# A change to a kernel

A Trainium2 kernel in Tile. Each change is traced through the code before it is run; then its result is given, and at the end why.

## The inputs

From the reference program:

~~~python
D_MODEL = 1024
BATCH = 1
SEQ = 512
DEPTH = 1
PLE_DIM = 256
N_HEADS = 8
HEAD_DIM = 64
N_KV_HEADS = 2
HEADS_PER_GROUP = N_HEADS // N_KV_HEADS
L_CMP = 32
D_STRIDE = 16
CMP_HIDDEN = 256
L_SLC = 64
N_SEL = 16
WINDOW = 512
Q_BLOCK = 128
N_BUCKETS = 32
MAX_EXACT = N_BUCKETS // 2
MAX_DISTANCE = 128
D_CONV = D_MODEL // 2
CONV_WIDTH = 31
D_FF = 2816
FFN_CONV_WIDTH = 3
EPS = 1e-6
NEG = -1e30
FORCE = 1e4
N_CONV_IN = 2 * D_CONV
N_Q = N_HEADS * HEAD_DIM
N_KV = 6 * N_KV_HEADS * HEAD_DIM
N_NSA_GATE = 3 * N_HEADS
N_MERGE = 2 * D_MODEL
N_IN = N_CONV_IN + N_Q + N_KV + N_NSA_GATE + N_MERGE
kernel_name = "hybrid_conformer_nsa_gated_block"
_first_inputs = setup_inputs
_narrow_inputs = setup_inputs
~~~

The reference program's inputs, by name, type and shape:

~~~text
x: float32 [1, 512, 1024]
p: float32 [1, 1, 512, 256]
rel_bias: float32 [32, 8]
norm_mix: float32 [1, 1024]
w_in: float32 [1, 1024, 4376]
conv_dw_w: float32 [1, 31, 512]
conv_dw_b: float32 [1, 512]
conv_ln_g: float32 [1, 512]
conv_ln_b: float32 [1, 512]
w_conv_out: float32 [1, 512, 1024]
cmp_pe_k: float32 [1, 32, 64]
cmp_pe_v: float32 [1, 32, 64]
w_ck1: float32 [1, 2048, 256]
w_ck2: float32 [1, 256, 64]
w_cv1: float32 [1, 2048, 256]
w_cv2: float32 [1, 256, 64]
w_attn_out: float32 [1, 512, 1024]
w_out: float32 [1, 1024, 1024]
norm_ffn: float32 [1, 1024]
w_up: float32 [1, 1024, 5632]
ffn_dw_w: float32 [1, 3, 5632]
ffn_dw_b: float32 [1, 5632]
w_down: float32 [1, 2816, 1024]
norm_ple: float32 [1, 1024]
w_ple_gate: float32 [1, 1024, 1024]
w_ple: float32 [1, 256, 1024]
norm_final: float32 [1024]
~~~

## The kernel

This version passes the check below. Parts that the changes do not touch are left out, as marked.

~~~python
import math
from contextlib import ExitStack
import numpy as np
import concourse.bass as bass
import concourse.tile as tile
from concourse import mybir
from concourse._compat import with_exitstack
F32 = mybir.dt.float32
F32R = mybir.dt.float32r
AF = mybir.ActivationFunctionType
ALU = mybir.AluOpType
AX = mybir.AxisListType
P = 128
S = 512
D = 1024
NT = S // P
KC = D // P
NH = 8
DH = 64
NG = 2
HPG = 4
NCMP = 31
L_CMP = 32
D_CONV = 512
CONV_W = 31
D_FF = 2816
NF = D_FF // P
PLE = 256
EPS = 1e-6
BIG = 1e30
ACT_SCALED = ((2,), (0,), (0, 1), (0, 1, 2))
N_BEFORE = 21
LATE = 2
PARTS = 2
X_AT = 6
CMP_AT = 9
Z_NAMES = "01cv2kKA3BCD"
SCORE_AT = {1: ((0, 1, 2, 3),), 2: ((0, 1), (2, 3)), 3: ((0, 1), (2,), (3,)), 4: ((0, 1), (2,), (3,), ())}
SCALE_AT = {1: ((0, 1, 2, 3),), 2: ((0, 1, 2, 3), ()), 3: ((0, 1), (2, 3), ()), 4: ((0, 2), (1, 3), (), ())}
CAT_WAIT = 1
TAPS_Z = (0.63, 0.63, 0.63, 0.63, 0.63, 0.63, 0.63, 0.63, 0.63, 0.63, 0.63, 0.71, 0.63, 0.63, 0.63, 0.63, 0.72, 0.72, 0.64, 0.7, 0.7, 0.7, 0.7, 0.7)
TAIL = (0, 0.41, 0.03, 0.41, 0.72, 0.86, 0.86, 0.72, 0.34, 0.36, 1.24, 0.86, 1.0, 0.86, 0.86, 0.86, 0.86, 0.86)
FILL = (2.0, 2.08, 2.08, 2.08, 2.08, 1.76, 1.8, 2.08, 1.29, 2.42, 2.42, 2.42, 2.42, 2.05, 2.09, 2.29, 1.86, 2.09)
N_STEPS = (1, 2, 3, 4)
ORDER = [(t, g, b) for t in (3, 2, 1, 0) for g in range(NG) for b in range(2)]
TAPS = (0.53, 0.94, 0.94, 0.94, 0.94, 0.9, 0.9, 0.9, 0.9, 2.1, 1.57, 2.63, 2.1, 0.7, 0.7, 0.7, 0.7, 0.74)
WARM = 3
WJ = 528
VL = 656
C_U = 0
C_Q = 1024
C_KV = 1536
C_NG = 2304
C_MG = 2328
def _t5_bucket(n):
    n = np.maximum(n, 0)
    nf = np.maximum(n, 16).astype(np.float32)
    large = 16 + (np.log(nf / np.float32(16)) / np.float32(math.log(8.0)) * np.float32(16)).astype(np.int32)
    return np.where(n < 16, n, np.minimum(large, 31))
def _constants():
    i = np.arange(VL)
    dist = 511 - i
    neg_onehot = np.zeros((33, VL), np.float32)
    bucket = np.where(dist >= 0, _t5_bucket(dist), 32)
    neg_onehot[bucket, i] = -1.0
    ident = np.eye(P, dtype=np.float32)
    cmask = (np.arange(P)[:, None] >= 16 * np.arange(8)[None, :] + 31).astype(np.float32)
    return neg_onehot, np.ascontiguousarray(np.concatenate([ident, cmask], axis=1))
@with_exitstack
def block_kernel(ctx: ExitStack, tc: tile.TileContext, x, p, rel_bias, norm_mix, w_in, conv_dw_w, conv_dw_b,
# ... lines 71 to 74 left out
    pool = lambda name, bufs, **kw: ctx.enter_context(tc.tile_pool(name=name, bufs=bufs, **kw))
    cst = pool("cst", 1)
    sb = pool("sb", 1)
    psum = pool("psum", 1, space=bass.MemoryType.PSUM)
    dram = pool("dram", 1, space=bass.MemoryType.DRAM)
    PHASE_TAGS = (("A", "B", "VV", "W", "accX", "aT", "oT"),
                  ("x2", "hf", "ppT", "ple", "tt", "second", "gain"))
    phases = [tc.tile_pool(name=name, bufs=1, reuse_waits="tile") for name in ("mixers", "channels")]
    phase = [phases[0].__enter__(), None]
    def next_phase():
        phases[0].__exit__(None, None, None)
        phase[:] = None, ctx.enter_context(phases[1])
    ctx.enter_context(tc.manual_schedule())
    def ps(shape=(P, 512)):
        return psum.tile(list(shape), F32, name="ps", tag="ps", bufs=8)
    def work(name, shape, dtype=F32, tag=None, bufs=1):
        tag = tag or name
        home = next((p_ for p_, tags in zip(phase, PHASE_TAGS) if tag in tags), sb)
        return home.tile(list(shape), dtype, name=name, tag=tag, bufs=bufs)
    def f32(ap):
        return ap.bitcast(F32)
    def hi_of(dst, src, scale=1.0):
        nc.scalar.activation(dst, src, AF.Copy, scale=scale)
    def lo_of(dst, src, hi, engine=nc.vector):
        engine.tensor_tensor(dst, src, f32(hi), op=ALU.subtract)
    def cols(w, k0, nk, c0, n):
        return w[k0 * P:(k0 + nk) * P, c0:c0 + n].rearrange("(k p) n -> p k n", p=P)
    def mm_w(o, hl, j, cs, a_hi, a_lo, start, stop):
        nc.tensor.matmul(o, hl[:, 0, j, cs], a_hi, start=start, stop=False)
        nc.tensor.matmul(o, hl[:, 0, j, cs], a_lo, start=False, stop=False)
        nc.tensor.matmul(o, hl[:, 1, j, cs], a_hi, start=False, stop=stop)
    def mm_block(o, hl, j0, a, start):
        for k in range(4):
            nc.tensor.matmul(o, hl[:, 0, j0 + k, :], a[:, 0, k, :], start=start and k == 0, stop=False, skip_group_check=True)
            nc.tensor.matmul(o, hl[:, 0, j0 + k, :], a[:, 1, k, :], start=False, stop=False, skip_group_check=True)
            nc.tensor.matmul(o, hl[:, 1, j0 + k, :], a[:, 0, k, :], start=False, stop=k == 3, skip_group_check=True)
    def mm_a(o, a_hi, a_lo, w_hi, w_lo, start, stop):
        nc.tensor.matmul(o, a_hi, w_hi, start=start, stop=False)
        nc.tensor.matmul(o, a_hi, w_lo, start=False, stop=False)
        nc.tensor.matmul(o, a_lo, w_hi, start=False, stop=stop)
    pieces = []
    def z_piece(c0):
        pieces.append((("z", c0), [cols(w_in, 0, KC, c0, P)], KC, P, "whl"))
    def cmp_piece(kv, q):
        pieces.append((("cmp", kv, q), [cols((w_ck1, w_cv1)[kv], 4 * q, 4, 0, 256)], 4, 256, None))
    ple = {}
    def rows_pieces(name, w, ks):
        for n in range(2):
            for i in range(0, len(ks), 2):
                nk = len(ks[i:i + 2])
                pieces.append(((name, n, ks[i]), [cols(w, ks[i], nk, 512 * n, 512)], nk, 512, "whl"))
    def ple_piece(n):
        pieces.append((("ple", n), [cols(w_ple, 0, 2, 512 * n, 512)], 2, 512, "whl"))
    def glu_pieces(c):
        return [C_U + D_CONV + c * P, C_U + c * P]
# ... lines 130 to 132 left out
    Z_ORDER = [c0 for name in Z_NAMES for c0 in by_name[name]] + [C_MG + m * P for m in range(16)]
    CMP_AFTER = CMP_AT
# ... lines 135 to 138 left out
    MIX_ORDER = tuple((name, m2) for name in ("co", "ao") for m2 in range(4))
    for name, m2 in MIX_ORDER:
        w = w_conv_out if name == "co" else w_attn_out
        pieces.append(((name, m2), [cols(w, 0, 4, 256 * m2, 256)], 4, 256, "whl"))
    rows_pieces("out", w_out, list(range(KC)))
    def up_raw(f):
        pieces.append((("11raw", f), [cols(w_up, 0, KC, f * P, P)], KC, P, "first"))
        pieces.append((("22raw", f), [cols(w_up, 0, KC, (NF + f) * P, P)], KC, P, "second"))
    def up_sums(*names):
        for name, f in names:
            pieces.append(((name, f), None, 4 if name == "22" else KC, P, "add" if name in ("a", "b") else "sum"))
    FFN_GROUPS = ((0, 7), (7, 14), (14, NF))
    DOWN_IN = {f1 + 1: (f0, f1) for f0, f1 in FFN_GROUPS if f1 < NF}
    up_raw(0)
    up_sums(("a", 0), ("b", 0))
    up_raw(1)
    ple_piece(0)
    up_sums(("11", 0), ("11", 1), ("t12", 0), ("a", 1), ("t12", 1), ("b", 1), ("t34", 0), ("22", 0))
    for f in range(1, NF):
        if f + 1 < NF:
            up_raw(f + 1)
            up_sums(("a", f + 1), ("b", f + 1))
        if f + 2 < NF:
            up_sums(("11", f + 1))
        if f in DOWN_IN:
            f0, f1 = DOWN_IN[f]
            rows_pieces("down%d" % f0, w_down, list(range(f0, f1)))
        up_sums(("t34", f))
        if f + 2 < NF:
            up_sums(("t12", f + 1))
        if f + 2 == NF:
            up_sums(("11", f + 1))
        up_sums(("22", f))
        if f + 2 == NF:
            up_sums(("t12", f + 1))
    rows_pieces("down%d" % FFN_GROUPS[-1][0], w_down, list(range(*FFN_GROUPS[-1])))
    ple_piece(1)
    rows_pieces("gate", w_ple_gate, list(range(KC)))
    CUT = 4
    class Stream:
        limit, parts = CUT, 1
        adds = 2
        dmas = cuts = taken = raws = wholes = seconds = hls = call = 0
        def __init__(self):
            self.raw, self.hl, self.asked, self.stages = {}, {}, {}, []
            self.block, self.sums = {}, {}
        def pump(self, force=False, most=9):
            most += self.cuts
            while self.stages:
                self.work()
            while self.cuts < min(self.dmas, most) and (force or self.asked[self.cuts] < self.call):
                i = self.cuts
                key, _, a, b, tag = pieces[i]
                if tag in ("first", "second"):
                    self.blocks(key[1], self.raw[i], tag)
                elif tag == "add":
                    if self.stages or not self.adds:
                        break
                    self.adds -= 1
                    self.add(*key)
                elif tag == "sum":
                    src, at = self.sums[key]
                    if self.hls >= self.limit or self.call < at:
                        break
                    hl = work("whl", (P, 2, a, b), F32R, tag="whl", bufs=CUT)
                    self.hl[i] = hl
                    self.cut(hl, src, a)
                    self.hls += 1
                    self.seconds -= key[0] == "22"
                    self.raws -= key[0] == "11"
                elif tag is not None:
                    if tag == "whl" and self.hls >= self.limit:
                        break
                    hl = work("whl", (P, 2, a, b), F32R, tag=tag, bufs=CUT if tag == "whl" else 1)
                    self.hl[i] = hl
                    self.cut(hl, self.raw[i], a)
                    self.hls += tag == "whl"
                    self.raws -= key != ("ple", 0)
                self.cuts += 1
            while self.dmas < len(pieces):
                i = self.dmas
                key, srcs, a, b, tag = pieces[i]
                if tag in ("sum", "add"):
                    self.asked[i] = self.call
                    self.dmas += 1
                    continue
                if key == ("ple", 0):
                    ple[0] = work("ple", (P, NT, 512))
                    raw = ple[0][:, 2:4, :]
                else:
                    n, home, most = self.raws, "wraw", 2
                    if tag is None:
                        n, home = self.wholes, "pT"
                    elif tag == "second":
                        n, home = self.seconds, "second"
                        if key[1] > 2:
                            home, most = "pT" if key[1] % 2 else "second", 3
                    if n == most:
                        break
                    raw = work("wraw", (P, a, b), tag=home, bufs=2)
                    self.raws += tag not in (None, "second")
                c = 0
                for src in srcs:
                    n = src.shape[-1]
                    nc.sync.dma_start(raw[:, :, c:c + n], src)
                    c += n
                self.raw[i], self.asked[i] = raw, self.call
                self.seconds += tag == "second"
                self.wholes += tag is None
                self.dmas += 1
            self.call += 1
        def blocks(self, f, raw, tag):
            for name, j in zip(("11", "21") if tag == "first" else ("12", "22"), (0, 4)):
                self.block[name, f] = raw[:, j:j + 4]
            if tag == "first":
                self.sums["11", f] = raw, self.call
            else:
                self.sums["22", f] = raw[:, 4:8], self.call
        def add(self, name, f):
            to = work("tt", (P, KC, P), tag="tt", bufs=3)
            at = lambda name: self.block[name, f]
            sub = lambda to, x_, y_: nc.gpsimd.tensor_tensor(to, x_, y_, op=ALU.subtract)
            if name == "a":
                t1, t2 = to[:, 0:4], to[:, 4:8]
                self.block["t2", f] = t2
                sub(t1, at("12"), at("11"))
                sub(t2, at("22"), t1)
                self.sums["t12", f] = to, self.call + 1
            else:
                sub(to[:, 4:8], at("21"), at("t2"))
                sub(to[:, 0:4], at("22"), at("12"))
                self.sums["t34", f] = to, self.call + 1
        def cut(self, hl, raw, a, engine=nc.vector):
            n = self.parts
            ks = [slice(a * j // n, a * (j + 1) // n) for j in range(n)]
            for j in range(n + 1):
                def stage(j=j):
                    if j < n:
                        hi_of(hl[:, 0, ks[j]], raw[:, ks[j]])
                    if j:
                        lo_of(hl[:, 1, ks[j - 1]], raw[:, ks[j - 1]], hl[:, 0, ks[j - 1]], engine)
                self.stages.append(stage)
            self.work()
        def work(self):
            if self.stages:
                self.stages.pop(0)()
        def take(self, *key):
            while pieces[self.taken][4] in ("first", "second", "add"):
                self.taken += 1
            i = self.taken
            assert pieces[i][0] == key, (pieces[i][0], key)
            if i >= self.cuts - 2:
                while self.stages:
                    self.work()
            self.taken += 1
            for _ in range(9):
                if self.cuts <= i:
                    self.pump(force=True)
                    while self.stages:
                        self.work()
            return self.hl[i] if pieces[i][4] is not None else self.raw[i]
        def done(self):
            self.hls -= 1
        def done_raw(self):
            self.wholes -= 1
    st = Stream()
    x_rows = x.rearrange("(t p) d -> t p d", p=P)
    xt = []
    def load_x(t):
        xt.append(work("xin", (P, D), tag="act", bufs=8))
        nc.sync.dma_start(xt[t], x_rows[t])
    def load_gain(g):
        gb = work("gain", (P, D), tag="gain") if phase[1] else work("gain", (P, D), tag="oT", bufs=2)
        nc.sync.dma_start(gb, bass.AP(tensor=g.tensor, offset=g.offset, ap=[[0, P], [1, D]]))
        return gb[:, 0:512], gb[:, 512:D]
    VNG = ((0, 3), (3, 3), (6, 2))
    vraw = work("vraw", (P, KC, 280), tag="B", bufs=2)
    def load_vng(k0, nk):
        nc.sync.dma_start(vraw[:, k0:k0 + nk, 0:P], cols(w_in, k0, nk, C_KV + 3 * P, P))
        nc.sync.dma_start(vraw[:, k0:k0 + nk, P:280], cols(w_in, k0, nk, C_KV + 5 * P, P + 24))
# ... lines 319 to 321 left out
    ci = cst.tile([P, P + 8], F32, name="ci")
# ... lines 323 to 330 left out
    load_x(3)
    st.pump()
    sg = cst.tile([P, NT, 3 * NH], F32, name="sg")
    mhalf = cst.tile([P, 1], F32, name="mhalf")
    nc.gpsimd.memset(mhalf, -0.5)
    ones = work("ones", (1, P), tag="sc", bufs=2)
    nc.gpsimd.memset(ones, 1.0)
    gain = [ps(), ps()]
    for n in range(2):
# ... lines 340 to 344 left out
    class Norm:
        def __init__(self, row, gain):
            self.row, self.gain = row, gain
            self.ss = work("ss", (P, 3), tag="ss", bufs=8)
        def half(self, n):
            return self.row[:, n * 512:(n + 1) * 512]
        def square_sum(self, i, n):
            junk = work("junk", (P, 512), tag="tmp", bufs=3)
            nc.scalar.activation(junk, self.half(n), AF.Square, scale=D ** -0.5, accum_out=self.ss[:, i:i + 1])
        def first(self):
            self.square_sum(0, 0)
            nc.gpsimd.tensor_scalar(self.ss[:, 1:2], self.ss[:, 0:1], EPS, None, op0=ALU.add)
        def second(self):
            self.square_sum(2, 1)
            self.finish()
        def finish(self):
            ss = self.ss
            self.rs = work("rstd", (P, 1), tag="rstd", bufs=4)
            nc.gpsimd.tensor_tensor(self.rs, ss[:, 2:3], ss[:, 1:2], op=ALU.add)
            nc.gpsimd.tensor_tensor(self.rs, self.rs, mhalf, op=ALU.pow)
        def rows(self, halves=False):
            if halves:
                self.h = [work("hhalf", (P, 512), tag="S", bufs=8) for _ in range(2)]
            else:
                h = work("hrow", (P, 2, 512), tag="pT", bufs=2)
                self.h = [h[:, n] for n in range(2)]
            for n in range(2):
                nc.vector.scalar_tensor_tensor(self.h[n], self.half(n), self.rs, self.gain[n],
                                               op0=ALU.mult, op1=ALU.mult)
        def to_T(self, hT, t):
            for n in range(2):
                pt = ps((P, 4, P))
                for k in range(4):
                    nc.tensor.transpose(pt[:, k, :], self.h[n][:, k * P:(k + 1) * P], ident)
                ks, ts = slice(4 * n, 4 * n + 4), slice(t * P, (t + 1) * P)
                hi_of(hT[:, 0, ks, ts], pt)
                lo_of(hT[:, 1, ks, ts], pt, hT[:, 0, ks, ts])
    def vec_rows(name, parts):
        R = sum(a.shape[0] for a in parts)
# ... lines 384 to 388 left out
        v = cst.tile([P, R], F32, name=name)
        def turn():
            pt = ps((P, P))
            nc.tensor.transpose(pt[:, :R], nat[:R, :], ident[:R, :R])
            nc.vector.tensor_copy(v, pt[:, :R])
# ... lines 394 to 396 left out
    VV = work("VV", (P, NT, 2 * NG, 2, DH), F32R, tag="VV")
    vng_w, vng_o = [], {}
    def vng_cut(i, engine):
        k0, nk = VNG[i]
        hl = work("vhl", (P, 2, nk, 280), F32R, tag="whl", bufs=CUT)
        hi_of(hl[:, 0], vraw[:, k0:k0 + nk])
        engine.tensor_tensor(hl[:, 1], vraw[:, k0:k0 + nk], f32(hl[:, 0]), op=ALU.subtract)
        vng_w.append(hl)
        st.hls += 1
    def vng(t, *parts):
        if t not in vng_o:
            vng_o[t] = ps((P, 280))
        o = vng_o[t]
# ... lines 410 to 416 left out
        if 2 in parts:
# ... lines 418 to 420 left out
            lo_of(VV[:, t, :, 1, :], v, VV[:, t, :, 0, :])
    norms = [Norm(xt[t], gain) for t in range(NT)]
    def norm_in(t):
        norms[t].first()
        norms[t].second()
        norms[t].rows()
    rel = cst.tile([33, NH], F32, name="rel")
    nc.gpsimd.memset(rel[32:33, :], -BIG)
    nc.sync.dma_start(rel[0:32, :], rel_bias)
    oh = work("oh", (33, VL), tag="act", bufs=8)
# ... lines 431 to 434 left out
    n0.first()
    h0 = work("hrow", (P, 2, 512), tag="pT", bufs=2)
    n0.h = [h0[:, n] for n in range(2)]
    nc.vector.tensor_tensor_reduce(n0.h[1], n0.half(1), n0.half(1), 1.0 / D, 0.0, op0=ALU.mult, op1=ALU.add,
# ... lines 439 to 445 left out
    norms[1].first()
    norms[1].second()
    norms[0].to_T(hT, 0)
    norms[1].rows()
    vng_cut(1, nc.vector)
    norms[2].first()
    norms[2].second()
    vng(0, 0)
    norms[1].to_T(hT, 1)
# ... lines 455 to 457 left out
    norms[3].first()
    norms[3].second()
    vng(0, 2)
    norms[2].to_T(hT, 2)
    norms[3].rows()
    vng(1, 0, 1, 2)
    norms[3].to_T(hT, 3)
    st.pump()
    vng(2, 0, 1, 2)
    turn_convw()
    turn_convv()
    vng(3, 0, 1, 2)
    half_gb = cst.tile([P, 8], F32, name="half_gb")
    nc.gpsimd.tensor_scalar(half_gb, convv[:, 4:12], 0.5, None, op0=ALU.mult)
    for _ in VNG:
        st.done()
    st.pump()
    W = work("W", (P, NH, WJ), tag="W")
    vdram = dram.tile([16, NH, VL], F32, name="vdram")
    def bias_table():
        vrow = work("vrow", (NH, VL), tag="act", bufs=8)
        for c0, c1 in ((0, 512), (512, VL)):
            pv = ps()
            nc.tensor.matmul(pv[:NH, :c1 - c0], rel, oh[:, c0:c1], start=True, stop=True)
            nc.scalar.activation(vrow[:, c0:c1], pv[:NH, :c1 - c0], AF.Copy)
        return vrow
    def bias_store(vrow):
        nc.sync.dma_start(vdram.rearrange("c h i -> h c i"), vrow.unsqueeze(1).to_broadcast([NH, 16, VL]))
    def bias_load():
        for a in range(0, P, 16):
            nc.sync.dma_start(W[a:a + 16], bass.AP(tensor=vdram.tensor, offset=vdram.offset + 127 - a,
                                                   ap=[[NH * VL - 1, 16], [VL, NH], [1, WJ]]))
            yield
    def z_chunk(c0, evac):
        st.pump()
        hl = st.take("z", c0)
        o = ps()
        for k in range(KC):
            mm_w(o, hl, k, slice(0, P), hT[:, 0, k, :], hT[:, 1, k, :], k == 0, k == KC - 1)
            if k % 2 == 1:
                st.work()
            yield
        st.done()
        evac(o)
    KQ = work("KQ", (P, 2, 2, NG, S), F32R, tag="B", bufs=2)
    QQ = work("QQ", (P, NH, S), F32R, tag="B", bufs=2)
    def k_evac(b, o):
        halves = (slice(0, DH), slice(DH, P))
        for g in range(NG):
            hi_of(KQ[halves[0], b, 0, g, :], o[halves[g], :])
        for g in range(NG):
            lo_of(KQ[halves[0], b, 1, g, :], o[halves[g], :], KQ[halves[0], b, 0, g, :])
        for part in range(2):
            for g in range(NG):
                hi_of(KQ[halves[1], b, part, g, :], f32(KQ[halves[0], b, part, g, :]))
    def q_evac(c, o):
        halves = (slice(0, DH), slice(DH, P))
        for r in range(2):
            hi_of(QQ[halves[0], 2 * c + r, :], o[halves[r], :], -0.125)
        for r in range(2):
            nc.vector.scalar_tensor_tensor(QQ[halves[1], 2 * c + r, :], o[halves[r], :], -0.125,
                                           f32(QQ[halves[0], 2 * c + r, :]), op0=ALU.mult, op1=ALU.subtract)
    KCt = cst.tile([P, 2, NG, 32], F32R, name="KCt")
    VC = cst.tile([32, NG, 2, DH], F32R, name="VC")
    nc.gpsimd.memset(f32(KCt), 0.0)
    nc.gpsimd.memset(f32(VC), 0.0)
    peT = cst.tile([P, 2, L_CMP], F32, name="peT")
    w2k = cst.tile([P, 2, 2, DH], F32, name="w2k")
    w2v = cst.tile([P, 2, DH], F32, name="w2v")
    def load_pe():
        pe_nat = work("pe_nat", (L_CMP, 2, NG, DH), tag="sc", bufs=2)
        for g in range(NG):
            nc.sync.dma_start(pe_nat[:, 0, g, :], cmp_pe_k)
            nc.sync.dma_start(pe_nat[:, 1, g, :], cmp_pe_v)
        return pe_nat
    def turn_pe(pe_nat):
        pe_ps = ps((P, 2, L_CMP))
        for kv in range(2):
            nc.tensor.transpose(pe_ps[:, kv, :], pe_nat[:, kv].rearrange("l g d -> l (g d)"), ident[:L_CMP, :L_CMP])
        nc.vector.tensor_copy(peT, pe_ps)
    def load_w2():
        for a in range(2):
            nc.sync.dma_start(w2k[:, :, a, :], w_ck2.rearrange("(k p) d -> p k d", p=P))
        nc.sync.dma_start(w2v, w_cv2.rearrange("(k p) d -> p k d", p=P))
    kpe, Xw = {}, {}
    def kpe_evac(kv, o):
        for ab in range(2):
            kp = work("kpe", (P, 512), tag="S", bufs=8)
            pe = peT[:, kv, 16 * ab:16 * ab + 16]
            nc.vector.tensor_tensor(kp.rearrange("p (c l) -> p c l", l=16), o.rearrange("p (c l) -> p c l", l=16),
                                    pe.unsqueeze(1).to_broadcast([P, 32, 16]), op=ALU.add)
            kpe[kv, ab] = kp
    def cmp_x(kv):
        Xw[kv] = []
        for ab in range(2):
            xa = work("X", (P, NG, S), tag="act", bufs=8)
            for g in range(NG):
                for r in range(2):
                    nc.sync.dma_start(xa[r * DH:(r + 1) * DH, g, 0:S - r], kpe[kv, ab][g * DH:(g + 1) * DH, r:S])
            Xw[kv].append(xa)
# ... lines 558 to 572 left out
    def cmp_hidden(kv):
        hid[kv] = work("hid", (P, 2, 2 * NCMP), tag="sc", bufs=2)
        for hf in range(2):
            nc.scalar.activation(hid[kv][:, hf, :], hid_ps[kv][hf].rearrange("p g c -> p (g c)"), AF.Gelu_apprx_tanh)
    def cmp_k():
        o = ps((P, NG, NCMP))
        for hf in range(2):
            nc.tensor.matmul(o.rearrange("p g c -> p (g c)"), w2k[:, hf].rearrange("p a d -> p (a d)"),
                             hid[0][:, hf, :], start=hf == 0, stop=hf == 1)
        hi_of(KCt[:, 0, :, 0:NCMP], o)
        lo_of(KCt[:, 1, :, 0:NCMP], o, KCt[:, 0, :, 0:NCMP])
    def cmp_v():
        o = ps((NCMP, NG, DH))
        for g in range(NG):
            for hf in range(2):
                nc.tensor.matmul(o[:, g, :], hid[1][:, hf, g * NCMP:(g + 1) * NCMP], w2v[:, hf, :],
                                 start=hf == 0, stop=hf == 1)
        hi_of(VC[0:NCMP, :, 0, :], o)
        lo_of(VC[0:NCMP, :, 1, :], o, VC[0:NCMP, :, 0, :])
    s2 = {}
    acc = work("acc", (P, 4, 512), tag="accX")
    chains = []
    def gate_evac(c, o):
        s2[c] = work("s2", (P, 512), tag="tmp", bufs=3)
        nc.scalar.activation(s2[c], o, AF.Sigmoid)
    def conv_evac(c, o):
        while c >= 3 and len(conv_left(c - 3)):
            next(conv_pace.gen)
        a = work("aT", (P, CONV_W - 1 + S), tag="aT", bufs=3)
        nc.gpsimd.memset(a[:, :CONV_W - 1], 0.0)
        nc.vector.tensor_tensor(a[:, CONV_W - 1:], o, s2[c], op=ALU.mult)
        k = CONV_W - 1
        nc.scalar.activation(acc[:, c, :], a[:, k:k + S], AF.Identity, scale=convw[:, 4 * k + c:4 * k + c + 1],
                             bias=convv[:, c:c + 1])
        chains.append([(c, a, k) for k in range(CONV_W - 1)])
# ... lines 608 to 664 left out
    def conv_left(c):
        return [1 for chain in chains for x_ in chain if x_[0] == c]
    mg = {}
    def mg_evac(m, o):
        if m % 2 == 0:
            mg[m // 2] = work("mg", (P, 2, 512), tag="act", bufs=8)
        nc.scalar.activation(mg[m // 2][:, m % 2, :], o, AF.Tanh, scale=0.5)
# ... lines 672 to 674 left out
    def part_hi(pt, n):
        n_pT[0] += 1
        if n_pT[0] % 3 == 0 and LATE == 2:
            a = work("pT", (P, 2, 512), F32R, tag="whl", bufs=CUT)
        else:
            a = work("pT", (P, 2, 512), F32R, tag="pT", bufs=2)
        hi_of(a[:n, 0, :], pt[:n])
        return a, lambda: lo_of(a[:n, 1, :], pt[:n], a[:n, 0, :])
    def pv_mm(po, v, a, n, start, stop):
        nc.tensor.matmul(po, v, a[:n, 0, :], start=start, stop=False)
        nc.tensor.matmul(po, v, a[:n, 1, :], start=False, stop=stop)
# ... lines 686 to 700 left out
    def cmp_probs(t):
        n = 8 * t + 8
        sc = sc_of[t]
        r = work("cr", (P, NH), tag="cr", bufs=2)
        nc.vector.tensor_reduce(r, sc[:, :, :n], axis=AX.X, op=ALU.add)
        nc.vector.reciprocal(r, r)
        nc.vector.tensor_tensor(r, r, sg[:, t, 0:3 * NH:3], op=ALU.mult)
        if t == 0:
            nc.vector.tensor_tensor(sc[:, :, :n], sc[:, :, :n], cmask.unsqueeze(1).to_broadcast([P, NH, n]), op=ALU.mult)
        nc.vector.tensor_tensor(sc[:, :, :n], sc[:, :, :n], r.unsqueeze(2).to_broadcast([P, NH, n]), op=ALU.mult)
    class Unit:
        def __init__(self, t, g, b):
            self.t, self.g, self.b, self.nk = t, g, b, (t + 1) * P
            self.m = work("am", (P, HPG), tag="am", bufs=4)
            self.sum = work("asum", (P, HPG), tag="asum", bufs=4)
            per = min(HPG, 512 // self.nk)
            self.n_s = HPG // per
            self.use_act = s_live[0] + self.n_s > 8
            if self.use_act:
                tiles = [work("S", (P, 2, 512), tag="act", bufs=8) for _ in range((self.n_s + 1) // 2)]
                halves = [x_[:, i, :] for x_ in tiles for i in range(2)]
            else:
                halves = [work("S", (P, 512), tag="S", bufs=8) for _ in range(self.n_s)]
                s_live[0] += self.n_s
            self.S = [halves[j // per][:, (j % per) * self.nk:(j % per + 1) * self.nk] for j in range(HPG)]
# ... lines 726 to 738 left out
        def expo(self, j):
            nc.scalar.activation(self.S[j], self.S[j], AF.Exp, scale=-1.0, bias=self.m[:, j:j + 1],
                                 accum_out=self.sum[:, j:j + 1])
        def ratio(self):
            self.r = work("ar", (P, HPG), tag="ar", bufs=4)
            s0 = self.g * HPG * 3 + 1 + self.b
            nc.vector.reciprocal(self.r, self.sum)
            nc.vector.tensor_tensor(self.r, self.r, sg[:, self.t, s0:s0 + 3 * HPG - 2:3], op=ALU.mult)
        def scale(self, j):
            if j in ACT_SCALED[self.t]:
                nc.scalar.activation(self.S[j], self.S[j], AF.Copy, scale=self.r[:, j:j + 1])
            else:
                nc.vector.tensor_scalar(self.S[j], self.S[j], self.r[:, j:j + 1], None, op0=ALU.mult)
        def turned(self, k):
            pt = ps()
            for j in range(HPG):
                nc.tensor.transpose(pt[:, j * P:(j + 1) * P], self.S[j][:, k * P:(k + 1) * P], ident)
            if k == self.t and not self.use_act:
                s_live[0] -= self.n_s
            return part_hi(pt, P)
        def pv(self, k, a):
            key = self.t, self.g
            first = key not in po_of
            if first:
                po_of[key] = ps()
            pv_mm(po_of[key], VV[:, k, self.b * NG + self.g].rearrange("p a d -> p (a d)"), a, P, first, False)
    s_live = [0]
    def cmp_turned(t, g):
        n = 8 * t + 8
        pt = ps()
        for j in range(HPG):
            nc.tensor.transpose(pt[:n, j * P:(j + 1) * P], sc_of[t][:, g * HPG + j, :n], ident)
        return part_hi(pt, n)
    def cmp_pv(t, g, a):
        n = 8 * t + 8
        pv_mm(po_of[t, g], VC[:n, g].rearrange("p a d -> p (a d)"), a, n, False, True)
    def o_evac(t, g):
        po = po_of[t, g]
        ts = slice(t * P, (t + 1) * P)
        tmp = work("otmp", (DH, 512), tag="tmp", bufs=3)
        nc.scalar.activation(tmp, po[DH:P, :], AF.Copy)
        for r in range(2):
            a = po[0:DH, :].rearrange("p (j q) -> p j q", q=P)[:, r::2, :]
            b_ = tmp.rearrange("p (j q) -> p j q", q=P)[:, r::2, :]
            nc.vector.tensor_tensor(oT[g][r * DH:(r + 1) * DH, :, ts], a, b_, op=ALU.add)
    def attention(order):
        units = [None] * len(order)
        cmp_seen, late = {}, []
        def step(place, fn=None):
            late.append(fn)
            yield place
            if len(late) > LATE:
                f = late.pop(0)
                if f:
                    f()
        def ahead(i):
            if i < len(order):
                units[i] = Unit(*order[i])
                t = order[i][0]
                if t not in cmp_seen:
                    cmp_seen[t] = i
                    cmp_scores(t)
        def close(i):
            if i < len(order):
                units[i].ratio()
                if cmp_seen[order[i][0]] == i:
                    cmp_probs(order[i][0])
# ... lines 806 to 815 left out
        exps = []
        for i, key in enumerate(order):
            t, g, b = key
            u = units[i]
            n = max(t + 1, N_STEPS[t])
# ... lines 821 to 847 left out
                def fn(t=t, g=g, a=a):
                    cmp_pv(t, g, a)
                    o_evac(t, g)
# ... lines 851 to 853 left out
    class Pace:
        def __init__(self, gen, rate):
            self.gen, self.rate, self.credit, self.live = gen, rate, 0.0, True
        def __call__(self, n=1.0):
            self.credit += self.rate * n
            while self.live and self.credit >= 1:
                self.credit -= 1
                try:
                    next(self.gen)
                except StopIteration:
                    self.live = False
        def drain(self):
            while self.live:
                self.credit = 1
                self.rate = 0
                self()
    conv_pace = Pace(conv_steps(), 1.0)
    def run(gen):
        for _ in gen:
            conv_pace()
    def evac_of(c0):
        if c0 < D_CONV:
            return lambda o: conv_evac(c0 // P, o)
        if c0 < C_Q:
            return lambda o: gate_evac((c0 - D_CONV) // P, o)
        if c0 < C_KV:
            return lambda o: q_evac((c0 - C_Q) // P, o)
        if c0 < C_KV + 2 * P:
            return lambda o: kpe_evac((c0 - C_KV) // P, o)
        if c0 < C_NG:
            return lambda o: k_evac((c0 - C_KV - 2 * P) // (2 * P), o)
        return lambda o: mg_evac((c0 - C_MG) // P, o)
    vrow = bias_table()
    st.parts = PARTS
# ... lines 888 to 922 left out
    def part_conv():
        for c in range(4):
            hi_of(cat[:, 0, 0, c, :], acc[:, c, :])
            lo_of(cat[:, 0, 1, c, :], acc[:, c, :], cat[:, 0, 0, c, :])
    def mixer_out(name, kind, m2, done):
        st.pump()
        hl = st.take(name, m2)
        for mm in range(2):
            m = 2 * m2 + mm
            o = ps()
            for k in range(4):
# ... lines 934 to 939 left out
    def conv_done_(m, o):
        g_ = mg[m // 2][:, m % 2, :]
        nc.vector.scalar_tensor_tensor(g_, g_, 1.0, o, op0=ALU.add, op1=ALU.mult)
    def fill_steps():
        nonlocal cat
        for c0 in Z_ORDER[N_BEFORE:]:
            yield from z_chunk(c0, evac_of(c0))
        conv_pace.drain()
        tail_pace.drain()
        cat = work("cat", (P, 2, 2, 4, S), F32R, tag="A")
        part_conv()
        for _ in range(CAT_WAIT):
            yield
        for m2 in range(4):
            yield from mixer_out("co", 0, m2, conv_done_)
    fill = Pace(fill_steps(), 1.0)
    for g in range(NG):
# ... lines 957 to 959 left out
    st.limit = CUT - 1 if LATE == 2 else CUT
# ... lines 961 to 968 left out
    st.limit, st.parts = CUT, 1
# ... lines 970 to 974 left out
    def attn_done(m, o):
        ysum[m] = work("t1", (P, 512), tag="S", bufs=8)
        nc.vector.scalar_tensor_tensor(ysum[m], mg[4 + m // 2][:, m % 2, :], 1.0, o, op0=ALU.add, op1=ALU.mult)
        nc.vector.tensor_tensor(ysum[m], ysum[m], mg[m // 2][:, m % 2, :], op=ALU.add)
    prows = []
    def load_p(tt):
        pr = work("prow", (P, 2, PLE), tag="tmp", bufs=3)
        nc.sync.dma_start(pr, p[2 * tt * P:2 * (tt + 1) * P, :].rearrange("(t p) e -> p t e", p=P))
        prows.append(pr)
    def p_parts(t):
        pt = ps((P, 2, P))
        for k in range(2):
            nc.tensor.transpose(pt[:, k, :], prows[t // 2][:, t % 2, k * P:(k + 1) * P], ident)
        ts = slice(t * P, (t + 1) * P)
        hi_of(ppT[:, 0, :, ts], pt)
        lo_of(ppT[:, 1, :, ts], pt, ppT[:, 0, :, ts])
    load_p(0)
    load_p(1)
    yT = {}
    for m2 in range(4):
        for _ in mixer_out("ao", 1, m2, attn_done):
            pass
        for m in (2 * m2, 2 * m2 + 1):
            yT[m] = work("y", (P, 2, 512), F32R, tag="act", bufs=8)
            hi_of(yT[m][:, 0], ysum[m], 0.5)
            nc.vector.scalar_tensor_tensor(yT[m][:, 1], ysum[m], 0.5, f32(yT[m][:, 0]), op0=ALU.mult, op1=ALU.subtract)
    next_phase()
    x2 = work("x2", (P, NT, D))
    ppT = work("ppT", (P, 2, 2, S), F32R)
    def rows_product(name, ks, a_of, done, late=None, filler=None, between=None, last=None, banks=None, order=range(NT),
                     cut_on=False):
        for n in range(2):
            o = [banks(n, t) if banks else ps() for t in range(NT)]
            def part(t, kk, hl):
                for j, k in enumerate(kk):
                    a_hi, a_lo = a_of(k, t)
                    mm_a(o[t], a_hi, a_lo, hl[:, 0, j, :], hl[:, 1, j, :], k == ks[0], k == ks[-1])
            hls = []
            for i in range(0, len(ks), 2):
                kk = ks[i:i + 2]
                st.pump()
                hl = st.take(name, n, ks[i])
                hls.append((kk, hl))
                if n == 0 or late is None:
                    for t in range(NT):
                        part(t, kk, hl)
                        if late is None and kk[-1] == ks[-1]:
                            done(t, n, o[t])
                        st.work()
                    st.done()
            if late is None:
                continue
            if n == 0:
                if name != "gate" and not cut_on:
                    st.pump()
                for t in range(NT):
                    done(t, n, o[t])
                    if name != "gate" and not cut_on and t == 1:
                        st.work()
                continue
            if between:
                between()
            before = None
            for t in order:
                if t == NT - 1 and last:
                    last(hls, o[t])
                    break
                for i, (kk, hl) in enumerate(hls):
                    part(t, kk, hl)
                    st.work()
                    if t == NT - 1:
                        st.done()
                        if i < 2:
                            st.pump()
                    if cut_on and before is not None:
                        late(before, i)
                done(t, n, o[t])
                if cut_on:
                    st.pump()
                elif before is not None:
                    late(before)
                before = t
            if filler:
                filler()
            if not last and not cut_on:
                late(NT - 1)
    def ple_half(n):
        hl = st.take("ple", n)
        if n:
            ple[n] = work("ple", (P, NT, 512), tag="hf", bufs=7)
        for t in range(NT):
            ts = slice(t * P, (t + 1) * P)
            o = ps()
            for k in range(2):
                mm_a(o, ppT[:, 0, k, ts], ppT[:, 1, k, ts], hl[:, 0, k, :], hl[:, 1, k, :], k == 0, k == 1)
            nc.scalar.activation(ple[n][:, t, :], o, AF.Copy, scale=0.5)
        st.done()
    def residual(t, n, o, gain):
        xs = x2[:, t, n * 512:(n + 1) * 512]
        nc.vector.tensor_tensor(xs, o, xs, op=ALU.add)
        if gain is None:
            return
        if n == 0:
            norms[t] = Norm(x2[:, t, :], gain)
            norms[t].first()
        else:
            norms[t].second()
            if gain is not gain_f:
                norms[t].rows()
    hf, hsum = {}, {}
    EVERY = ("s1", "s2", "s3", "s4", "a22")
    def row_sums(t):
        if t < 2:
            return
        a11, a12, a21, a22 = *norms[t - 2].h, *norms[t].h
        s12, s34 = [work("hsum", (P, 2, 512), tag="pT", bufs=2) for _ in range(2)]
        s1, s2, s3, s4 = s12[:, 0], s12[:, 1], s34[:, 0], s34[:, 1]
        hsum[t] = s1, s2, s3, s4
        nc.vector.tensor_tensor(s1, a21, a22, op=ALU.add)
        nc.vector.tensor_tensor(s2, s1, a11, op=ALU.subtract)
        nc.gpsimd.tensor_tensor(s3, a11, a21, op=ALU.subtract)
        nc.gpsimd.tensor_tensor(s4, a12, s2, op=ALU.subtract)
    def turn_halves(t, names):
        src_of = dict(zip(EVERY, (*hsum[t], norms[t].h[1]))) if t >= 2 else \
            dict(zip(("a11", "a12"), norms[t].h))
        for name in names if t >= 2 else ("a11", "a12"):
            src = src_of[name]
            if name not in hf:
                hf[name] = work("hf", (P, 2, 4, 256), F32R, tag="hf", bufs=7)
            pt = ps((P, 4, P))
            for k in range(4):
                nc.tensor.transpose(pt[:, k, :], src[:, k * P:(k + 1) * P], ident)
            ts = slice(t % 2 * P, t % 2 * P + P)
            hi_of(hf[name][:, 0, :, ts], pt)
            lo_of(hf[name][:, 1, :, ts], pt, hf[name][:, 0, :, ts])
    def fw(k, c):
        return ffnw[k // 2][:, (k % 2) * 44 + c:(k % 2) * 44 + c + 1]
    gates, values = [ps(), ps()], [ps(), ps()]
    LO, HI = slice(0, 256), slice(256, 512)
    act, first = {}, {}
    class Pair:
        def __init__(self, f):
            self.f, self.gate, self.value = f, gates[f % 2], values[f % 2]
            self.b1 = self.t12 = None
        def m1(self):
            self.first = ps()
            self.b1 = self.b1 or st.take("11", self.f)
            mm_block(self.first[:, LO], self.b1, 0, hf["a11"], True)
        def seed_value(self):
            nc.scalar.activation(self.value[:, HI], self.first[:, LO], AF.Copy)
        def seed_gate(self):
            nc.scalar.activation(self.gate[:, LO], self.first[:, LO], AF.Copy)
        def take_t12(self):
            if self.t12 is None:
                self.t12 = st.take("t12", self.f)
                return lambda: None
            return st.done
        def m5(self):
            used = self.take_t12()
            o = ps()
            mm_block(o[:, LO], self.t12, 0, hf["s1"], True)
            used()
            self.m5_ = work("m5", (P, 256), tag="sc", bufs=2)
            nc.scalar.activation(self.m5_, o[:, LO], AF.Copy)
        def m6(self):
            used = self.take_t12()
            mm_block(self.value[:, HI], self.t12, 4, hf["s2"], False)
            used()
            nc.scalar.activation(self.value[:, LO], self.value[:, HI], AF.Copy)
        def m2(self):
            mm_block(self.gate[:, LO], self.b1, 4, hf["a12"], False)
            st.done()
        def m7(self):
            self.t34 = st.take("t34", self.f)
            mm_block(self.value[:, HI], self.t34, 0, hf["s3"], False)
            nc.scalar.activation(self.gate[:, HI], self.value[:, HI], AF.Copy)
        def m3(self):
            b22 = st.take("22", self.f)
            mm_block(self.value[:, LO], b22, 0, hf["s4"], False)
            st.done()
        def m4(self):
            mm_block(self.gate[:, HI], self.t34, 4, hf["a22"], False)
            st.done()
        def taps(self, u, o, c):
            for k in (1, 0):
                d = 2 - k
                nc.vector.scalar_tensor_tensor(u[:, d:], o[:, :S - d], fw(k, c), u[:, d:], op0=ALU.mult, op1=ALU.add)
        def after(self):
# ... lines 1163 to 1179 left out
            yield
            o = uv if f + 1 in DOWN_IN or f >= NF - 2 else ps()
            nc.vector.tensor_tensor(o, self.gate, uv, op=ALU.mult)
            a = act[f] = work("a", (P, 2, 512), F32R, tag="act", bufs=8)
            hi_of(a[:, 0], o)
            yield
            lo_of(a[:, 1], o, a[:, 0])
    gain_f = load_gain(norm_ffn)
    for t in range(NT):
        p_parts(t)
    for t in range(NT):
        nc.sync.dma_start(x2[:, t, :], x_rows[t])
    pairs = {}
    def ready(t):
        norms[t].rows(halves=True)
        row_sums(t)
    def out_done(t, n, o):
        residual(t, n, o, gain_f)
        if n and t != 3:
            ready(t)
    TURNS = {(0, 2): (0, ()), (2, 3): (2, ("s1", "s2")), (1, 2): (1, ()), (1, 3): (2, ("s3", "s4", "a22"))}
    def out_late(t, i):
        if (t, i) in TURNS:
            turn_halves(*TURNS[t, i])
    def before_last():
        ready(3)
        st.adds = len(pieces)
        st.pump(most=1)
        ple_half(0)
        st.work()
        pairs[0] = Pair(0)
        pairs[0].m1()
        st.work()
        turn_halves(3, ("s1",))
        pairs[0].seed_value()
        pairs[0].seed_gate()
        pairs[1] = Pair(1)
        pairs[1].m1()
        turn_halves(3, ("s2",))
        pairs[1].seed_value()
        pairs[1].seed_gate()
    rows_product("out", list(range(KC)),
                 lambda k, t: (yT[k][:, 0, t * P:(t + 1) * P], yT[k][:, 1, t * P:(t + 1) * P]),
                 out_done, out_late, before_last,
                 banks=lambda n, t: (gates + values)[t] if n else ps(), order=(0, 2, 1, 3), cut_on=True)
    tails = []
    def step():
        for tail in list(tails):
            if next(tail, tails) is tails:
                tails.remove(tail)
    def slot(product, then=None, cut=True):
        product()
        if then:
            then()
        st.work()
        if cut:
            st.pump()
        step()
    def down(f0, f1, gain, *late, **kw):
        rows_product("down%d" % f0, list(range(f0, f1)),
                     lambda k, t: (act[k][:, 0, t * P:(t + 1) * P], act[k][:, 1, t * P:(t + 1) * P]),
                     lambda t, n, o: residual(t, n, o, gain), *late, **kw)
    def drain():
        while tails:
            step()
    for f in range(NF):
        this, coming = pairs[f], pairs.get(f + 1)
        if f == 0:
            slot(this.m5)
            turn_halves(3, ("s3",))
            slot(coming.m2)
            slot(this.m6)
            turn_halves(3, ("s4",))
            slot(coming.m5)
            turn_halves(3, ("a22",))
            slot(this.m7)
            slot(this.m2)
        else:
            cut = f not in DOWN_IN
            slot(this.m6, cut=cut)
            if f > 1:
                slot(this.m2, cut=cut and f + 1 < NF)
            else:
                step()
            if f + 1 < NF:
                coming = pairs[f + 1] = Pair(f + 1)
            if f in DOWN_IN:
                coming.b1 = st.take("11", f + 1)
                step()
                step()
                st.pump(most=1)
                step()
                st.work()
                drain()
                down(*DOWN_IN[f], None)
            if f + 2 < NF:
                slot(coming.m1)
            else:
                step()
            slot(this.m7)
            slot(coming.m5 if f + 2 < NF else coming.m1 if f + 1 < NF else this.m5)
        tails.append(this.after())
        slot(this.m3, coming.seed_value if 0 < f < NF - 1 else None)
        slot(this.m4, coming.seed_gate if 0 < f < NF - 1 else None)
    drain()
    gain_p = load_gain(norm_ple)
    hpT = [work("hpT", (P, 2, KC, P), F32R, tag="hf", bufs=7) for t in range(NT)]
    down(*FFN_GROUPS[-1], gain_p, lambda t: norms[t].to_T(hpT[t], 0), lambda: ple_half(1))
    gain_o = load_gain(norm_final)
    out_rows = out.rearrange("(t p) d -> t p d", p=P)
    sig = {}
    def gate(t, c0, c1, o):
        s_ = work("pg", (P, 512), tag="S", bufs=8)[:, :c1 - c0]
        nc.scalar.activation(s_, o, AF.Tanh, scale=0.5)
        nc.vector.scalar_tensor_tensor(s_, s_, 1.0, ple[c0 // 512][:, t, c0 % 512:c0 % 512 + c1 - c0], op0=ALU.add, op1=ALU.mult)
        nc.vector.tensor_tensor(x2[:, t, c0:c1], x2[:, t, c0:c1], s_, op=ALU.add)
    def gate_done(t, n, o):
        gate(t, n * 512, n * 512 + 512, o)
        if n == 0:
            norms[t] = Norm(x2[:, t, :], gain_o)
        else:
            norms[t].square_sum(2, 1)
            finish(t)
    def finish(t):
        norms[t].finish()
        nc.vector.tensor_tensor(x2[:, t, 512:], x2[:, t, 512:], gain_o[1], op=ALU.mult)
        nc.scalar.activation(x2[:, t, 0:512], x2[:, t, 0:512], AF.Copy, scale=norms[t].rs)
        nc.vector.tensor_scalar(x2[:, t, 512:], x2[:, t, 512:], norms[t].rs, None, op0=ALU.mult)
        nc.sync.dma_start(out_rows[t, :, 512:], x2[:, t, 512:])
        nc.sync.dma_start(out_rows[t, :, 0:512], x2[:, t, 0:512])
    def gate_last(hls, o):
        t = NT - 1
        ss = norms[t].ss
        for h in range(2):
# ... lines 1314 to 1320 left out
        for h in range(2):
# ... lines 1322 to 1324 left out
            if h == 0:
                nc.gpsimd.tensor_tensor(ss[:, 1:2], ss[:, 1:2], ss[:, 0:1], op=ALU.add)
        finish(t)
    def gate_first():
        for t in range(NT):
            norms[t].first()
            nc.vector.tensor_tensor(x2[:, t, 0:512], x2[:, t, 0:512], gain_o[0], op=ALU.mult)
# ... lines 1332 to 1334 left out
_INS = ["x", "p", "rel_bias", "norm_mix", "w_in", "conv_dw_w", "conv_dw_b", "conv_ln_g", "conv_ln_b", "w_conv_out",
        "cmp_pe_k", "cmp_pe_v", "w_ck1", "w_ck2", "w_cv1", "w_cv2", "w_attn_out", "w_out", "norm_ffn", "w_up",
        "ffn_dw_w", "ffn_dw_b", "w_down", "norm_ple", "w_ple_gate", "w_ple", "norm_final"]
_LAYERED = set(_INS) - {"x", "p", "rel_bias", "norm_final"}
def kernel(**inputs):
# ... lines 1340 to 1343 left out
    for name in _INS:
        a = np.asarray(inputs[name])
        if name in _LAYERED or name == "x":
            a = a[0]
        elif name == "p":
# ... lines 1349 to 1351 left out
    for name, a in arrays.items():
        args[name[3:]] = nc.dram_tensor(name, a.shape, mybir.dt.from_np(a.dtype), kind="ExternalInput").ap()
    args["out"] = nc.dram_tensor("out_0", (S, D), F32, kind="ExternalOutput").ap()
# ... lines 1355 to 1359 left out
~~~

## The check

Each version is built for the chip and then run in the instruction-level simulator with its race detector on. The run must end, and the outputs must be finite and agree with the reference within bounds. A version can fail by a data race, a semaphore race, a deadlock, NaN or inf, wrong values, a read of memory that it has not written, or a refusal by the build. The simulator fills memory that was never written with NaN and refuses most reads of bytes that still belong to an earlier tile. Tile gives a tile its slot at its first write; tiles of one tag take their slots in the order in which the code first writes them, while other ready work may be reordered; a deadlock over slots is found when the kernel is built.

## Change 1, to the kernel above

~~~diff
--- before.py
+++ after.py
@@ -153,7 +153,7 @@
     up_sums(("a", 0), ("b", 0))
     up_raw(1)
     ple_piece(0)
-    up_sums(("11", 0), ("11", 1), ("t12", 0), ("a", 1), ("t12", 1), ("b", 1), ("t34", 0), ("22", 0))
+    up_sums(("11", 0), ("a", 1), ("11", 1), ("t12", 0), ("t34", 0), ("b", 1), ("t12", 1), ("22", 0))
     for f in range(1, NF):
         if f + 1 < NF:
             up_raw(f + 1)
@@ -177,11 +177,12 @@
     CUT = 4
     class Stream:
         limit, parts = CUT, 1
-        adds = 2
+        adds = 1
         dmas = cuts = taken = raws = wholes = seconds = hls = call = 0
         def __init__(self):
             self.raw, self.hl, self.asked, self.stages = {}, {}, {}, []
             self.block, self.sums = {}, {}
+            self.last, self.mark = None, work("mark", (P, 1))
         def pump(self, force=False, most=9):
             most += self.cuts
             while self.stages:
@@ -203,6 +204,8 @@
                     hl = work("whl", (P, 2, a, b), F32R, tag="whl", bufs=CUT)
                     self.hl[i] = hl
                     self.cut(hl, src, a)
+                    if key[0] == "22" and key[1] > 0 or key == ("11", 0):
+                        self.last = f32(hl[:, 1, a - 1, P - 1:])
                     self.hls += 1
                     self.seconds -= key[0] == "22"
                     self.raws -= key[0] == "11"
@@ -231,8 +234,8 @@
                         n, home = self.wholes, "pT"
                     elif tag == "second":
                         n, home = self.seconds, "second"
-                        if key[1] > 2:
-                            home, most = "pT" if key[1] % 2 else "second", 3
+                        if key[1] > 1:
+                            home, most = "second" if key[1] % 2 else "pT", 3 if 3 in hsum else n
                     if n == most:
                         break
                     raw = work("wraw", (P, a, b), tag=home, bufs=2)
@@ -260,6 +263,9 @@
             sub = lambda to, x_, y_: nc.gpsimd.tensor_tensor(to, x_, y_, op=ALU.subtract)
             if name == "a":
                 t1, t2 = to[:, 0:4], to[:, 4:8]
+                if self.last is not None:
+                    nc.gpsimd.tensor_copy(self.mark, self.last)
+                    self.last = None
                 self.block["t2", f] = t2
                 sub(t1, at("12"), at("11"))
                 sub(t2, at("22"), t1)
@@ -1050,7 +1056,7 @@
                         late(before, i)
                 done(t, n, o[t])
                 if cut_on:
-                    st.pump()
+                    st.pump(most=1 if t == NT - 1 else 9)
                 elif before is not None:
                     late(before)
                 before = t
@@ -1091,8 +1097,9 @@
         s1, s2, s3, s4 = s12[:, 0], s12[:, 1], s34[:, 0], s34[:, 1]
         hsum[t] = s1, s2, s3, s4
         nc.vector.tensor_tensor(s1, a21, a22, op=ALU.add)
+        st.work()
         nc.vector.tensor_tensor(s2, s1, a11, op=ALU.subtract)
-        nc.gpsimd.tensor_tensor(s3, a11, a21, op=ALU.subtract)
+        nc.vector.tensor_tensor(s3, a11, a21, op=ALU.subtract)
         nc.gpsimd.tensor_tensor(s4, a12, s2, op=ALU.subtract)
     def turn_halves(t, names):
         src_of = dict(zip(EVERY, (*hsum[t], norms[t].h[1]))) if t >= 2 else \
@@ -1197,19 +1204,20 @@
         residual(t, n, o, gain_f)
         if n and t != 3:
             ready(t)
-    TURNS = {(0, 2): (0, ()), (2, 3): (2, ("s1", "s2")), (1, 2): (1, ()), (1, 3): (2, ("s3", "s4", "a22"))}
+        if n and t == 0:
+            st.adds = 2
+    TURNS = {(0, 2): (0, ()), (2, 3): (2, ("s1", "s2")), (1, 2): (2, ("s3", "s4", "a22")), (1, 3): (1, ())}
     def out_late(t, i):
         if (t, i) in TURNS:
             turn_halves(*TURNS[t, i])
+        if t == 1 and i in (1, 3):
+            st.pump(most=1)
     def before_last():
         ready(3)
         st.adds = len(pieces)
-        st.pump(most=1)
         ple_half(0)
-        st.work()
         pairs[0] = Pair(0)
         pairs[0].m1()
-        st.work()
         turn_halves(3, ("s1",))
         pairs[0].seed_value()
         pairs[0].seed_gate()
@@ -1218,6 +1226,7 @@
         turn_halves(3, ("s2",))
         pairs[1].seed_value()
         pairs[1].seed_gate()
+        st.pump(most=1)
     rows_product("out", list(range(KC)),
                  lambda k, t: (yT[k][:, 0, t * P:(t + 1) * P], yT[k][:, 1, t * P:(t + 1) * P]),
                  out_done, out_late, before_last,
@@ -1250,10 +1259,10 @@
             slot(coming.m2)
             slot(this.m6)
             turn_halves(3, ("s4",))
+            slot(this.m2)
+            slot(this.m7)
+            turn_halves(3, ("a22",))
             slot(coming.m5)
-            turn_halves(3, ("a22",))
-            slot(this.m7)
-            slot(this.m2)
         else:
             cut = f not in DOWN_IN
             slot(this.m6, cut=cut)
~~~

### Trace

1. The diff, hunk by hunk.
 - `up_sums(...)` after `ple_piece(0)`: the order becomes 11/0, a1, 11/1, t12/0, t34/0, b1, t12/1, 22/0.
 - `adds = 1` replaces 2. `self.mark` is a new [128, 1] fp32 tile under its own tag.
 - `self.last` stores one column of a `whl` tile, for 22/f with f > 0 and for 11/0.
 - Second raws with f > 1: even f goes to `pT`, odd f to `second`, held back until `3 in hsum`.
 - `add("a")` gains a GpSimd `tensor_copy(self.mark, self.last)`.
 - `rows_product` pumps with `most=1` at t = 3 when `cut_on`.
 - `row_sums` gains `st.work()`, and s3 moves to VectorE.
 - `out_done` sets `st.adds = 2` at t = 0, n = 1. TURNS swaps two entries. `out_late` pumps at (1,1) and (1,3).
 - `before_last` loses one pump and two `st.work()`, and ends with a pump.
 - The f = 0 slots become m5, coming.m2, m6, m2, m7, coming.m5.

2. Does `take` still meet the pieces in order? `assert pieces[i][0] == key` skips only first, second and add. The takes are ple/0, then 11/0 and 11/1 in the two `m1` calls, t12/0 in `this.m5`, t34/0 in `this.m7`, t12/1 in `coming.m5`, and 22/0 in `m3`. The new list without its adds is 11/0, 11/1, t12/0, t34/0, t12/1, 22/0. They agree, and from f = 1 onward neither side changed.

3. Can the add budget stall a forced take? a0 uses the single add, so b0 breaks until `st.adds = 2`. That is set in `out_done(0, 1)`, and the loop then calls `st.pump()`, so b0 runs and one add is left. All "out" takes lie before these pieces. ple/0 lies after b0, but its take comes after `st.adds = len(pieces)`. A late add would therefore be done by `pump(force=True)`.

4. The `whl` slots, four of them, by hand. In n = 1 the four "out" tiles are held.
 - t = 3, i = 0: `done` gives 3, and the pump cuts ple/0 (4).
 - i = 1: `done` gives 3, and the pump cuts 11/0 (4). Then `out_late(1, 1)` flushes its stages and does a1, the remaining add.
 - i = 2 and 3: two `done` calls give 2. The pump at (1,3) cuts 11/1 (3).
 - After `done(3, ...)`, `most=1` cuts t12/0 (4).
 - `ple_half(0)` gives 3, and the pump closing `before_last` cuts t34/0 (4).
 - f = 0: the pump after m5 does b1, and t12/1 breaks at 4. coming.m2 gives 3 and t12/1 is cut. m6 runs the second use of t12/0, gives 3, and 22/0 is cut. this.m2 gives 3.
 
 Each new tile follows, in code, the last read of the tile it replaces. m7, coming.m5 and m3 find their pieces cut. No cycle over `whl`.

5. Are lo parts emitted before use, with `st.work()` calls removed? `take` flushes when `i >= self.cuts - 2`, and every pump begins with `while self.stages`. t12/0's lo is emitted by `st.work()` in `row_sums(3)`. t34/0's lo is emitted by the flush in t12/0's take, where t12/0 stands at cuts - 2. Nothing reads an unwritten lo half.

6. The `tt` ring of three: a0, b0, a1, then b1. b1 wants a0's slot, whose reader t12/0 is cut earlier in the list. a2 wants b0's slot, read by t34/0, also earlier. b2 wants a1's slot, read by b1 and t12/1, both earlier. That closes.

7. Can 11/1 before b1 lose the raw that b1 reads? `self.raws -= key[0] == "11"` permits a later raw while `at("21")` of f = 1 is unread. 11raw/2 takes the slot of f = 0. 11raw/3 may be issued before b1 in code, into the slot of f = 1; the release depends on every accessor, so the DMA waits for b1. b1 needs raw 1, loaded earlier, and a1 and t12/0's cut, both earlier in the list. The wait on the sync queue has no path back to itself. The old list had the same pair of positions, and the dependencies just listed close it.

8. `pT` has two slots. hsum[2] takes both. Its s1 and s2 are turned at (2,3) and its s3, s4 at (1,2), all before `ready(3)` writes hsum[3]. 22raw/2 cannot pass `3 if 3 in hsum else n`, since `n == most` breaks. Its first chance is the pump at the end of `before_last`. By then s12 of t = 3 has its last reads in code: turns of s1 and s2, and the GpSimd s4. s34 is read by the turns of s3 and s4 in f = 0, and none of those depend on raw 2. A middle trip: 22raw/4 needs fewer than three seconds outstanding, so 22/1 has been cut and only f = 2 and 3 are held. f = 6 follows 22/3, leaving 4 and 5. At the end, f = 20 is in `pT` and f = 21 in `second`. At most two of each parity are live, against two buffers. `hsum` is named inside `pump`, and reaching 22raw/2 before `hf, hsum = {}, {}` would be a name error; 11raw/2 precedes it and needs 11/0 cut, which falls after that line.

9. The mark copy. `self.last` is [128, 1]: b is P for 11 and 22, and a - 1 is 7 or 3. The source and target are SBUF fp32, so GpSimd may read and write them. Is that column written yet? `cut` emits only hi at once, but "add" breaks on `self.stages`, so the lo has been emitted. Could the tile have been replaced? The next piece that runs after 11/0 is a1, and after 22/f the next sum or add is a(f+2) where it exists; no `whl` tile is made in between. Once the adds end, `last` is never read. a2 follows 22/0, which sets nothing, so `None` skips it. `mark` is written only by GpSimd and never read. The Trainium skill's GPSIMD page warns that consecutive Pool instructions do not hold the eight cores together, yet each core here writes its own partitions, and `sub` does not read `mark`. The growth in SBUF is one small padded tile; the total cannot be formed.

10. The arithmetic at f = 0. m1 needs a11 for t = 0 and 1: turned at (0,2) and (1,3), both before the filler. `hf` tiles are first written a11, a12, s1, s2, s3, s4, a22, seven for seven buffers. t = 3's turns: s1 before m5, s2 before m6, s3 before m7, s4 before m3, a22 before m4. coming.m5 uses s1.

11. Does moving m2 ahead of m7 disturb the gate bank? m2 adds into `gate[:, LO]` seeded by `seed_gate`. m7 adds into value HI and copies to `gate[:, HI]`, a disjoint half. The Trainium skill's PSUM page says ScalarE writes leave the written bits alone, so accumulation without start needs them set already. The "out" product of n = 1 wrote all 512 columns of gates and values, and m1 starts in its own bank. The sums stay right, and Tile orders the engines on one bank.

12. s3 on VectorE reads `norms[1].h` and `norms[3].h`, both produced by VectorE with Tile's waits, and writes s34[:, 0] while GpSimd writes s34[:, 1]; the bytes are disjoint. `m5_` keeps two `sc` buffers in the same write order.

13. Lines of `after` and `conv_steps` are left out; neither was changed. No fault was found. The riskiest new access is the mark's read of a `whl` column, closed by `if self.stages or not self.adds: break` and by the add coming next in the list. Next comes the `pT` sharing, closed by `3 if 3 in hsum else n`. The forecast is a pass, with the unseen space total and the builder's slot check as residual risk.

Verdict before the run: it passes the check (chance of passing: 84 in 100).

### Result

The version passed the check.

## Why change 1 passed

A near version deadlocked:

~~~text
DeadlockException: Deadlock detected!
Tile wraw_3749 (needed by I-3750, InstDMACopy from kernel.py::246) is waiting for a slot of tag 'wraw' (without tag= or offset=, a tile's tag is its name) of pool 'sb' (bufs=2); all of that tag's slots are held by wraw_3518, wraw_3688.
Tile hsum_3765 (needed by I-3769, InstTensorTensor from kernel.py::1102) is waiting for a slot of tag 'pT' of pool 'sb' (bufs=2); all of that tag's slots are held by hsum_3764, wraw_3690.
If the tiles on a line above must be live at the same time, raise bufs= for their tag or give some of them another tag.
  line 1364, in kernel: with tile.TileContext(nc) as tc:
~~~

From that version to this one:

~~~diff
--- before.py
+++ after.py
@@ -236,5 +236,5 @@
                         n, home = self.seconds, "second"
                         if key[1] > 1:
-                            home, most = "second" if key[1] % 2 else "pT", 3
+                            home, most = "second" if key[1] % 2 else "pT", 3 if 3 in hsum else n
                     if n == most:
                         break
~~~

The easiest place to break is tag `pT`, two slots shared by `hsum` tiles and, from this change on, the second raws with even f from 2 on. `row_sums(3)` makes s12 and s34 there, first written by the s1 and s3 lines. 11/0 is cut during the last row tile of "out", which frees a `wraw` count, so the same `pump` goes on to 22raw/2 before `ready(3)`.

With `most` at 3, as in the near version, that DMA is issued at once. Its message shows the result: `hsum_3765` waits for `pT`, held by `hsum_3764` and `wraw_3690`. Line 1102 is the s3 line, so `hsum_3765` is s34; by the order of the code the two holders are s12 and 22raw/2. The readers of 22raw/2 (a2, b2, the 22/2 cut) come later in the code, behind turns that read s34, so its slot cannot be freed; s12's slot cannot be freed either, since the GpSimd s4 line reads s12 and writes s34. `wraw_3749`, likely 11raw/3, waits alongside.

Here `3 if 3 in hsum else n` makes `n == most` true, so the loading loop breaks. `hsum[3]` exists only after `row_sums(3)` has asked for both tiles, and the next pump closes `before_last`. 22raw/2 then follows s12, whose readers do not need it. The rule, as the check states it: tiles of one tag get slots in the code's order of first writes.

On a chip. No chip run of this version is shown, and a pass in the simulator leaves that open.

The trace in hindsight. The forecast was right. Step 8 decided it: it named the `pT` sharing, found that 22raw/2 cannot pass the guard, placed its first chance at the pump closing `before_last`, and checked that the readers of s12 and s34 do not need raw 2. It closed the risk that the near version's message shows. Step 13 ranked the mark's read above it, though the near run points at `pT`. The pass settles, for the simulator and builder, the two doubts left open: the space total that step 9 could not form, and the slot check. Step 13 set the left-out lines of `after` and `conv_steps` aside as unchanged; no step rested on a guess.

To carry over. When a prefetch is moved onto a tag that short-lived tiles also use, list that tag's first writes in code order and check that no prefetched tile whose readers come later gets in ahead of a tile those readers wait for and leaves too few slots for it.
